# A change to a kernel

A Trainium2 kernel in raw Bass. Each change is traced through the code before it is run; then its result is given, and at the end why.

## The inputs

From the reference program:

~~~python
D_MODEL = 1024
BATCH = 1
SEQ = 512
DEPTH = 2
MEM_LEN = 256
EPS = 1e-6
ATTN_HEADS = 4
ATTN_HEAD_DIM = 64
ATTN_WIDTH = ATTN_HEADS * ATTN_HEAD_DIM
DILATED_PATTERNS = ((128, 1), (512, 4), (2048, 16))
WINDOW_BLOCK = 128
ROPE_THETA = 500000.0
ROPE_DIM = ATTN_HEAD_DIM // 4
CONV_GROUPS = 4
CONV_WIDTH = D_MODEL // 4
CONV_K = 3
GDN_HEADS = 4
GDN_HEAD_DIM = 128
GDN_WIDTH = GDN_HEADS * GDN_HEAD_DIM
GDN_CONV_K = 4
GDN_CHUNK = 64
MIX_WIDTH = ATTN_WIDTH + CONV_WIDTH + GDN_WIDTH
IN_SPLITS = (ATTN_WIDTH, ATTN_WIDTH, ATTN_WIDTH,
             CONV_WIDTH, CONV_WIDTH, CONV_WIDTH,
             GDN_WIDTH, GDN_WIDTH, GDN_WIDTH, GDN_HEADS, GDN_HEADS, GDN_WIDTH)
IN_WIDTH = 3 * ATTN_WIDTH + 3 * CONV_WIDTH + 4 * GDN_WIDTH + 2 * GDN_HEADS
XATTN_HEADS = 4
XATTN_HEAD_DIM = D_MODEL // XATTN_HEADS
XATTN_WIDTH = XATTN_HEADS * XATTN_HEAD_DIM
FFN_HIDDEN = -(-8 * D_MODEL // (3 * 256)) * 256
GRID_W = 64
CTX_LEN = 256
HEAD_DIM = 64
ROPE_THETA_2 = 10000.0
def setup_inputs(seed=0):
    out = dict(first_inputs(seed))
    for name, value in second_inputs(seed + 1).items():
        if name != "x":
            out[name + "_2"] = value
    return out
def setup_inputs(seed=0):
    import zlib
    import numpy as np
    out = dict(_drawn_inputs(seed))
    spreads = {}
    factors = {'gdn_norm': 3.819,
     'norm_xattn_pre': 2.991,
     'norm_xattn_post': 2.98,
     'norm_ffn_pre': 2.729,
     'norm_ffn_post': 3.915,
     'ctx_2': 8.0,
     'c_ctx_2': 3.63,
     'mod_b_2': 8.0,
     'norm_g_2': 8.0,
     'a_q_gain_2': 8.0,
     'a_k_gain_2': 8.0,
     'b_sink_2': 8.0,
     'c_dw_b_2': 60.599,
     'c_ln_g_2': 32.172,
     'c_ln_b_2': 64.0,
     'd_rpb_2': 169.419}
    for name, (base, spread) in spreads.items():
        noise = np.random.default_rng([zlib.crc32(name.encode()), seed]).standard_normal(out[name].shape)
        drawn = base * np.exp(spread * noise) if base else spread * noise
        out[name] = __import__('jax').numpy.asarray(drawn.astype(out[name].dtype))
    for name, factor in factors.items():
        out[name] = (out[name] * factor).astype(out[name].dtype)
    return out
~~~

## The kernel

This version passes the check below. Parts that the changes do not touch are left out, as marked.

~~~python
from contextlib import ExitStack
import numpy as np
import concourse.bass as bass
from concourse import mybir
P = 128
D = 1024
KC = D // P
S = 512
TT = S // P
M = 256
MT = M // P
DEPTH = 2
EPS = 1e-6
AH, AD = 4, 64
GH, GD = 4, 128
# ... lines 16 to 18 left out
FH = 2816
FC = FH // P
# ... lines 21 to 23 left out
CC = 4
# ... lines 25 to 27 left out
RAW, SPLIT = 3, 2
UNROLL = RAW * SPLIT
# ... lines 30 to 33 left out
def in_jobs():
    jobs = []
    for h in range(GH):
        jobs += [(f"gk{h}", GKK + P * h, P), (f"gq{h}", GQ + P * h, P), (f"gv{h}", GV + P * h, P)]
    jobs.insert(3, ("ab", GA, 2 * GH))
    for c in range(2):
        jobs += [(f"aq{c}", AQ + P * c, P), (f"ak{c}", AK + P * c, P), (f"av{c}", AV + P * c, P)]
    for c in range(2):
        jobs += [(f"cg{c}", CG + P * c, P), (f"cx{c}", CX + P * c, P), (f"cb{c}", CB + P * c, P)]
    jobs += [(f"gg{h}", GG + P * h, P) for h in range(GH)]
    return jobs
# ... lines 45 to 83 left out
def packed_weights(inputs):
# ... lines 85 to 91 left out
    tiles = blocks.reshape(-1, KC, P, P).transpose(0, 2, 1, 3)
# ... lines 93 to 126 left out
def packed_params(inputs):
    c = param_columns()
    out = np.zeros((P, c.n), np.float32)
    def put(name, a):
        at, width = c[name]
# ... lines 132 to 171 left out
def constants():
# ... lines 173 to 175 left out
    def put(name, a):
        at, width = c[name]
# ... lines 178 to 225 left out
class Book:
    def __init__(self, known=None):
        self.known = known
        self.marks, self.count, self.jobs, self.tiles = {}, {}, {}, 0
        self.uses, self.next_bank, self.held = [0] * BANKS, 0, set()
        self.sem = None
# ... lines 232 to 234 left out
    def done(self, name, *key, by=1):
        self.count[name] = self.count.get(name, 0) + by
        self.mark((name, *key), name, self.count[name])
        return self.sem(name), by
    def loaded(self, name, *key):
        return self.done(name, *key, by=16)
    def when(self, *event):
        name, value = self.known.marks[event] if self.known else ("start", 1)
        if name == "bank_free":
            n, use = self.known.jobs[value]
            name, value = f"bank_free{n}", use + 1
        return self.sem(name), value
    def claim(self, pe, banks, *key, hold=False):
        n = self.next_bank
        while n in self.held:
            n = (n + 1) % BANKS
        self.next_bank = (n + 1) % BANKS
        assert key not in self.jobs, key
        self.jobs[key] = n, self.uses[n]
        if self.uses[n]:
            pe.wait_ge(self.sem(f"bank_free{n}"), self.uses[n])
        self.uses[n] += 1
        if hold:
            self.held.add(n)
        return banks[n]
    def release(self, *key):
        self.held.discard(self.jobs[key][0])
    def filled(self, *key):
        return self.done("bank_filled", *key)
    def bank(self, eng, banks, *key):
        eng.wait_ge(*self.when("bank_filled", *key))
        return banks[self.known.jobs[key][0] if self.known else 0]
    def freed(self, *key, also=None):
        n = self.known.jobs[key][0] if self.known else 0
        if also:
            self.mark(also, "bank_free", key)
        return self.sem(f"bank_free{n}"), 1
    def tile_used(self, *key):
        self.tiles += 1
        if key:
            self.mark(("bank_filled", *key), "w_used", self.tiles)
        return self.sem("w_used"), 1
def build(nc, dram, out, book, stop=None):
    f32, f32r, i32 = mybir.dt.float32, mybir.dt.float32r, mybir.dt.int32
    ALU, ACT, AX = mybir.AluOpType, mybir.ActivationFunctionType, mybir.AxisListType
    done, loaded, when = book.done, book.loaded, book.when
# ... lines 281 to 283 left out
    def sem(name):
        if name not in sems:
            sems[name] = ctx.enter_context(nc.semaphore(name))
        return sems[name]
    book.sem = sem
    def sb(stack, name, shape, dt=f32):
        return stack.enter_context(nc.sbuf_tensor(name, shape, dt))
    with ctx:
        hT = sb(ctx, "hT", [P, KC, S])
        w_raw = sb(ctx, "w_raw", [P, RAW, KC * P])
        w_hi = sb(ctx, "w_hi", [P, SPLIT, KC * P], f32r)
# ... lines 295 to 298 left out
        rstd = sb(ctx, "rstd", [P, S])
        mod = sb(ctx, "mod", [P, DEPTH, 3 * KC, 2])
        mod_sum = sb(ctx, "mod_sum", [P, 2, P])
        mod_gain = sb(ctx, "mod_gain", [P, 2, KC])
        cond = sb(ctx, "cond", [P, KC, 2])
        col = sb(ctx, "col", [P, 256])
        with ExitStack() as a1:
            a_hi = sb(a1, "a_hi", [P, KC, S], f32r)
            a_lo = sb(a1, "a_lo", [P, KC, S], f32r)
# ... lines 308 to 312 left out
            mod_raw = sb(a1, "mod_raw", [P, 2, KC * P])
# ... lines 314 to 330 left out
        with ExitStack() as u1:
            g_qkv = sb(u1, "g_qkv", [P, 12, S])
            g_gate = sb(u1, "g_gate", [P, GH, S])
            with ExitStack() as u1a:
# ... lines 335 to 338 left out
                s_buf = sb(u1a, "s_buf", [P, 3, S])
# ... lines 340 to 355 left out
        with ExitStack() as u2:
# ... lines 357 to 359 left out
            y_x = sb(u2, "y_x", [P, KC, S])
# ... lines 361 to 392 left out
        banks = [ctx.enter_context(nc.psum_tensor(f"bank{i}", [P, 512], f32)) for i in range(BANKS)]
# ... lines 394 to 396 left out
        def G(name, c):
            return par[:, pc[name][0] + c:pc[name][0] + c + 1]
        def head(ap, h):
            return ap[:, P * h:P * h + P]
        ones, ident = C("ones"), C("ident")
        filled, freed = book.filled, book.freed
        def claim(pe, *key, hold=False):
            return book.claim(pe, banks, *key, hold=hold)
        def bank(eng, *key):
            return book.bank(eng, banks, *key)
        tiles = book.known.tiles if book.known else UNROLL * 2
        turns = tiles // UNROLL
        def load_tile(sp, t, slot, first):
            if not first:
                sp.wait_ge(sem("w_split"), t - (RAW - 1))
            sp.dma_start(w_raw[:, slot, :], dram["w_tiles"][t]).then_inc(sem(f"w_loaded{slot}"), 16)
        def load_weights(sp):
            for t in range(RAW):
                load_tile(sp, t, t, True)
            with sp.Fori(1, tiles // RAW, 1) as n:
                for s in range(RAW):
                    load_tile(sp, n * RAW + s, s, False)
            for t in range(RAW * (tiles // RAW), tiles):
                load_tile(sp, t, t % RAW, False)
        def wait_tile(eng, t, uses, raw, first):
            eng.wait_ge(sem(f"w_loaded{raw}"), 16 * uses)
            if not first:
                eng.wait_ge(sem("w_used"), t - (SPLIT - 1))
        def split_tile(pool, t, uses, raw, slot, first, rounded=False):
            if not rounded:
                wait_tile(pool, t, uses, raw, first)
                zero = C("zero").broadcast_to([P, KC * P])
                nc.gpsimd.tensor_tensor(w_hi[:, slot, :], w_raw[:, raw, :], zero, ALU.add)\
                  .then_inc(sem("w_rounded"), 1)
            pool.wait_ge(sem("w_rounded"), t + 1)
            nc.gpsimd.tensor_tensor(w_lo[:, slot, :], w_raw[:, raw, :], w_hi[:, slot, :].bitcast(f32),
                                    ALU.subtract).then_inc(sem("w_split"), 1)
        def split_range(pool, start, end, rounded=False):
            head_end, tail = min(-(-start // UNROLL) * UNROLL, end), end // UNROLL * UNROLL
            if start == 0:
                head_end = UNROLL
            for t in [*range(start, head_end)]:
                split_tile(pool, t, t // RAW + 1, t % RAW, t % SPLIT, t < SPLIT, rounded)
            if head_end < tail:
                with pool.Fori(head_end // UNROLL, tail // UNROLL, 1) as n:
                    for s in range(UNROLL):
                        split_tile(pool, n * UNROLL + s, n * SPLIT + s // RAW + 1, s % RAW, s % SPLIT, False, rounded)
            for t in range(max(head_end, tail), end):
                split_tile(pool, t, t // RAW + 1, t % RAW, t % SPLIT, False, rounded)
        def split_weights(pool):
            pool.wait_ge(*when("params", 1))
            start = 0
            for l in range(DEPTH):
                kv = first_tile("w_xkv", l)
                split_range(pool, start, kv)
                split_range(pool, kv, kv + 2 * KC, rounded=True)
                start = kv + 2 * KC
            split_range(pool, start, max(tiles, start))
        def round_tile_act(act, t):
            wait_tile(act, t, t // RAW + 1, t % RAW, False)
            act.activation(w_hi[:, t % SPLIT, :], w_raw[:, t % RAW, :], ACT.Copy).then_inc(sem("w_rounded"), 1)
        blocks = [0]
        def product(pe, *args, **options):
            for _ in product_steps(pe, *args, **options):
                pass
        def product_steps(pe, key, inputs, kc=KC, width=P, need=None):
            outs = [claim(pe, name, *key, hold=True) for name, _, _, _ in inputs]
            for k in range(kc):
                t, b = divmod(blocks[0], KC)
                if b == 0:
                    pe.wait_ge(sem("w_split"), t + 1)
                if need:
                    for event in need(k):
                        pe.wait_ge(*when(*event))
                wh = w_hi[:, t % SPLIT, b * P:b * P + width]
                wl = w_lo[:, t % SPLIT, b * P:b * P + width]
                for i, (name, hi, lo, n) in enumerate(inputs):
                    o = outs[i][:width, :n]
                    pe.matmul(o, wh, hi[:, k, :n], start=k == 0, stop=False)
                    pe.matmul(o, wh, lo[:, k, :n], start=False, stop=False)
                    mm = pe.matmul(o, wl, hi[:, k, :n], start=False, stop=k == kc - 1)
                    last = i == len(inputs) - 1
                    if k == kc - 1 and not last:
                        mm.then_inc(*filled(name, *key))
                if b == KC - 1:
                    mm.then_inc(*book.tile_used(*((name, *key) if k == kc - 1 else ())))
                elif k == kc - 1:
                    mm.then_inc(*filled(name, *key))
                blocks[0] += 1
                if k == kc - 1:
                    for name, _, _, _ in inputs:
                        book.release(name, *key)
                yield
# ... lines 490 to 494 left out
        def high_act(act, key, gain, src, hi, n, sources, c):
            act.wait_ge(*when(*sources(c)))
            act.activation(hi[:, c, :n], src[:, c, :n], ACT.Copy, scale=G(gain, c)).then_inc(*done("hi", *key, c))
        def squares_act(act, key, src, n, wait=None):
# ... lines 499 to 504 left out
        def rms_act(act, key, n, scale=1.0 / D):
            b = bank(act, "ssq", *key)
            act.activation(col[:, 0:n // P], b[:, 0:n // P], ACT.Sqrt, bias=C("eps"), scale=scale)\
               .then_inc(*freed("ssq", *key, also=("rms", *key)))
        def rstd_act(act, key, n):
            b = bank(act, "rstd", *key)
            act.activation(rstd[:, :n], b[:, :n], ACT.Copy).then_inc(*freed("rstd", *key, also=("rstd_in", *key)))
# ... lines 512 to 520 left out
        def spread_dve(dve, key, n):
            m = n // P
            dve.wait_ge(*when("rms", *key))
# ... lines 524 to 538 left out
        def post_norm_act(act, key, y, between=None, rms=True):
            for c in range(KC):
                if between:
                    between(c)
                b = bank(act, "y", *key, c)
                act.activation(y[:, c, :], b[:, :], ACT.Copy).then_inc(*freed("y", *key, c, also=("y_in", *key, c)))
                act.wait_ge(*when("y_in", *key, c))
                if c >= 2:
                    act.wait_ge(*when("sq_added", *key, c - 2))
                act.activation(sq[:, c % 2, :], y[:, c, :], ACT.Square).then_inc(*done("sq", *key, c))
            if rms:
                rms_act(act, key, S)
# ... lines 551 to 563 left out
        def post_scale_dve(dve, key, gain, y, b, c):
            dve.scalar_tensor_tensor(out=y[:, c, :], in0=y[:, c, :], scalar=G(gain, c), in1=b[:, :],
                                     op0=ALU.mult, op1=ALU.mult)\
               .then_inc(*(freed("rstd", *key, also=("y_normed", *key, c)) if c == KC - 1
# ... lines 568 to 576 left out
        def split_act(act, src, c, key, n=S, hi=None):
            act.activation((a_hi if hi is None else hi)[:, c, :n], src, ACT.Copy).then_inc(*done("hi", *key, c))
        def split_dve(dve, src, c, key, n=S, hi=None, lo=None):
# ... lines 580 to 585 left out
        def att_scores_pe(pe, key, u, unit):
            for i, (k0, nk, mms, _) in enumerate(unit["parts"]):
# ... lines 588 to 590 left out
                mm.then_inc(*filled("s", *key, u, i))
        def att_turn_pe(pe, key, u, unit, s):
            pe.wait_ge(*when("p", *key, u))
            c = 0
            for i, (k0, nk, _, _) in enumerate(unit["parts"]):
# ... lines 596 to 599 left out
                mm.then_inc(*filled("pt", *key, u, i))
        def att_values_pe(pe, key, units, us, pt, vt):
# ... lines 602 to 614 left out
            for o in range(len(vt(0, head_no))):
                b = claim(pe, "o", *key, us[-1], o)
                for n, kt in enumerate(order):
                    lo, hi = spans[kt]
                    v = vt(kt, head_no)[o]
                    mm = pe.matmul(b[:v.shape[-1], lo - base:hi - base], v, pt[:, kt, lo - base:hi - base],
                                   start=n == 0, stop=n == len(order) - 1, skip_group_check=True)
                mm.then_inc(*filled("o", *key, us[-1], o))
        def head_end(units, u):
# ... lines 624 to 630 stand in the diff
            pending = None
            for u in range(len(units) + ahead + 1):
# ... lines 633 to 639 stand in the diff
                v = u - ahead
                if 0 <= v < len(units):
                    att_turn_pe(pe, key, v, units[v], s)
                    if head_end(units, v):
                        pending = v
            if fill:
                for _ in fill:
# ... lines 647 to 653 stand in the diff
                if u >= ns:
                    dve.wait_ge(*when("bank_filled", "pt", *key, u - ns, len(units[u - ns]["parts"]) - 1))
                c = 0
                for i, (k0, nk, _, mask) in enumerate(parts):
                    b = bank(dve, "s", *key, u, i)
                    m = C("zero").broadcast_to([P, nk]) if mask is None else mask
                    if i:
                        dve.wait_ge(*when("s_in", *key, u, i - 1))
                    first = units[u]["sink"] if units[u].get("sink") is not None else -3.0e38
                    dve.tensor_tensor_reduce(s[:, u % ns, c:c + nk], b[:, :nk], m, 1.0,
                                             att_col(u, i - 1) if i else first, ALU.add, ALU.max,
                                             att_col(u, i))\
                       .then_inc(*freed("s", *key, u, i, also=("s_in", *key, u, i)))
                    c += nk
                dve.wait_ge(*when("s_in", *key, u, len(parts) - 1))
                if u >= 2:
                    dve.wait_ge(*when("p", *key, u - 2))
                dve.tensor_scalar(att_col(u, 2), att_col(u, len(parts) - 1), -1.0, None, ALU.mult)\
                   .then_inc(*done("max", *key, u))
            def divide(u):
                n = sum(nk for _, nk, _, _ in units[u]["parts"])
                dve.wait_ge(*when("exp", *key, u))
                if units[u].get("sink") is not None:
                    dve.tensor_tensor(att_col(u, 3), att_col(u, 3), att_col(u, 5), ALU.add)\
                       .then_inc(*done("sum_sink", *key, u))
                    dve.wait_ge(*when("sum_sink", *key, u))
                dve.reciprocal(att_col(u, 4), att_col(u, 3)).then_inc(*done("rsum", *key, u))
                dve.wait_ge(*when("rsum", *key, u))
                dve.tensor_scalar(s[:, u % ns, :n], s[:, u % ns, :n], att_col(u, 4), None, ALU.mult)\
                   .then_inc(*done("p", *key, u))
            for u in range(len(units) + 1):
                if u < len(units):
                    if before:
                        before(u)
# ... lines 688 to 693 stand in the diff
            for u in range(len(units) + ns):
                if u < len(units):
                    n = sum(nk for _, nk, _, _ in units[u]["parts"])
                    act.wait_ge(*when("max", *key, u))
                    if units[u].get("sink") is not None:
                        act.activation(att_col(u, 5), units[u]["sink"], ACT.Exp, bias=att_col(u, 2))\
                           .then_inc(*done("exp_sink", *key, u))
                    act.activation(s[:, u % ns, :n], s[:, u % ns, :n], ACT.Exp, bias=att_col(u, 2),
# ... lines 702 to 706 left out
                if 0 <= v < len(units):
                    unit = units[v]
                    for i, (k0, nk, _, _) in enumerate(unit["parts"]):
                        b = bank(act, "pt", *key, v, i)
                        base = units[group_of(units, v)[0]]["q0"]
                        q0 = unit["q0"] - base
                        act.activation(pt[:, k0 // P:(k0 + nk) // P, q0:q0 + P],
                                       b[:, :nk].rearrange("p (k q) -> p k q", q=P), ACT.Copy)\
                           .then_inc(*freed("pt", *key, v, i, also=("pt_in", *key, v, i)))
                    if head_end(units, v):
# ... lines 717 to 723 stand in the diff
        def conv_index(name):
            return int(name[2]) + {"gq": 0, "gk": 4, "gv": 8}[name[:2]]
        def att_units(l):
            units = []
            for h in range(AH):
                lo = AD * (h % 2)
                for t in range(TT):
                    q = a_qk[lo:lo + AD, 2 * (h // 2), P * t:P * t + P]
                    k = a_qk[lo:lo + AD, 2 * (h // 2) + 1, 0:P * (t + 1)]
                    units.append({"head": h, "group": h, "q0": P * t,
                                  "parts": [(0, P * (t + 1), [(q, k)], cmask[:, P * (TT - 1 - t):S])]})
            return units
        def in_product_pe(pe, l):
            for i, (name, _, width) in enumerate(JOBS):
                product(pe, (l,), [(name, a_hi, a_lo, S)], width=width,
                        need=inputs_ready(("mix", l)) if i == 0 else None)
                if i == 2:
# ... lines 741 to 752 stand in the diff
                    i = GDN.index(name)
                    x, y, w = pad[:, i % 2, :], acc[:, i % 2, :], conv_index(name) * GK
                    dve.tensor_tensor(x[:, GK - 1:GK - 1 + S], b[:, :], rstd[:, :], ALU.mult)\
                       .then_inc(*freed(name, l, also=("conv_in", l, i)))
# ... lines 757 to 759 left out
                    for j in range(GK):
                        tap = G(f"conv_gdn{l}", w + j)
# ... lines 762 to 771 left out
                elif kind in ("aq", "ak"):
                    c = int(name[2])
                    dve.scalar_tensor_tensor(out=a_qk[:, 2 * c + (kind == "ak"), :], in0=b[:, :],
                                             scalar=AD ** -0.5 if kind == "aq" else 1.0, in1=rstd[:, :],
                                             op0=ALU.mult, op1=ALU.mult)\
                       .then_inc(*freed(name, l, also=("qk_in", l, 2 * c + (kind == "ak"))))
                elif kind == "av":
                    dve.tensor_tensor(a_v[:, int(name[2]), :], b[:, :], rstd[:, :], ALU.mult)\
                       .then_inc(*freed(name, l, also=("av_in", l, int(name[2]))))
                elif kind in ("cg", "cx", "cb"):
                    j = ("cg", "cx", "cb").index(kind)
                    if j == 0 and name[2] == "1":
                        dve.wait_ge(*when("short", l, 0))
                    dve.tensor_tensor(cv_in[:, j, :], b[:, :], rstd[:, :], ALU.mult)\
# ... lines 786 to 794 stand in the diff
            dve.wait_ge(*when("silu", l, len(GDN) - 1))
            dve.tensor_tensor(x[:, GK - 1:GK - 1 + S], cv_in[:, 0, :], cv_in[:, 1, :], ALU.mult)\
               .then_inc(*done("short_in", l, c))
            dve.wait_ge(*when("short_in", l, c))
            for j in range(CK):
                tap = G(f"conv_short{l}", CK * c + j)
# ... lines 801 to 807 left out
            dve.wait_ge(*when("short_tap", l, c, CK - 1))
            dve.wait_ge(*when("cb", l, c))
            dve.tensor_tensor(tmp[:, 2 + c, :], cv_in[:, 2, :], y, ALU.mult).then_inc(*done("short", l, c))
        def in_product_act(act, l):
# ... lines 812 to 820 stand in the diff
                b = claim(pe, "swap", l, i)
                pe.matmul(b[:, :], C("rope1"), a_qk[:, i, :], start=True, stop=True).then_inc(*filled("swap", l, i))
            pe.wait_ge(*when("av_in", l, 0))
            pe.wait_ge(*when("av_in", l, 1))
            for g in range(2):
                b = claim(pe, "avt", l, g)
# ... lines 827 to 830 left out
                mm.then_inc(*filled("avt", l, g))
        def att_prep_dve(dve, l):
            dve.wait_ge(*when("rope_table", 1))
            for i in range(4):
# ... lines 835 to 841 left out
                dve.tensor_tensor(a_qk[:, i, :], a_qk[:, i, :], s_buf[:, i % 2, :], ALU.add)\
                   .then_inc(*done("roped", l, i))
            dve.wait_ge(*when("roped", l, 3))
        def att_prep_act(act, l):
            act.dma_start(cmask[:, :], dram["count_mask"]).then_inc(*loaded("cmask", l))
            for g in range(2):
                b = bank(act, "avt", l, g)
                act.activation(a_vt[:, 2 * g:2 * g + 2, :], b[:, :].rearrange("p (t n) -> p t n", t=2), ACT.Copy)\
                   .then_inc(*freed("avt", l, g, also=("avt_in", l, g)))
        def att_take_act(l):
            def take(act, u):
                h = u // TT
                b = bank(act, "o", "att", l, u, 0)
                act.activation(tmp[AD * (h % 2):AD * (h % 2) + AD, h // 2, :], b[0:AD, :], ACT.Copy)\
                   .then_inc(*freed("o", "att", l, u, 0, also=("att_out", l, h)))
            return take
        def ssq_pe(pe, key, n):
# ... lines 859 to 862 left out
            mm.then_inc(*filled("ssq", *key))
        def rstd_pe(pe, key, n):
            pe.wait_ge(*when("spread", *key))
            b = claim(pe, "rstd", *key)
            pe.matmul(b[:, :n], ones, spread[:, :n], start=True, stop=True).then_inc(*filled("rstd", *key))
# ... lines 868 to 880 left out
        def gdn_pe(pe, l):
            b = claim(pe, "l2", l)
            for i in range(2 * GH):
# ... lines 884 to 889 left out
                mm.then_inc(*(filled("l2", l) if i == 2 * GH - 1 else done("l2_mm", l, i)))
# ... lines 891 to 894 left out
            mm.then_inc(*filled("abt", l))
# ... lines 896 to 898 left out
            pe.matmul(b[:, NH:2 * NH], ones, cols(GL), start=True, stop=True).then_inc(*filled("decay", l))
            for n in range(TT):
                for w, name in enumerate(ROWS):
                    pe.wait_ge(*when("diag", l, n, w))
                    b = claim(pe, "row", l, n, w)
                    pe.matmul(b[:, :], ones, (spread if w % 2 == 0 else sqacc)[:, :], start=True, stop=True)\
                      .then_inc(*filled("row", l, n, w))
            for n in range(TT):
# ... lines 907 to 913 left out
                mm.then_inc(*filled("kk", l, n))
# ... lines 915 to 917 left out
                mm.then_inc(*filled("kq", l, n))
                for name, j in (("kt", 1), ("vt", 2)):
# ... lines 920 to 922 left out
                    mm.then_inc(*filled(name, l, n))
            for n in range(TT):
# ... lines 925 to 928 left out
                mm.then_inc(*filled("x1", l, n))
            for s in range(1, 7):
                for n in range(TT):
# ... lines 932 to 937 left out
                    mm.then_inc(*filled("y", l, s, n))
                for n in range(TT):
                    pe.wait_ge(*when("y_in", l, s, n))
                    pe.wait_ge(*when("xt", l, s - 1, n))
                    if s < 6:
# ... lines 943 to 946 left out
                        mm.then_inc(*filled("px", l, s, n))
# ... lines 948 to 951 left out
                    mm.then_inc(*filled("pxt", l, s, n))
            for n in range(TT):
                tok = slice(P * n, P * n + P)
                st = state[:, (n - 1) % 2, :]
                if n:
# ... lines 957 to 960 left out
                    mm.then_inc(*filled("ks", l, n))
# ... lines 962 to 969 left out
                mm.then_inc(*filled("vn", l, n))
# ... lines 971 to 1273 left out
        ROPED = ["ak", "bk"] + [f"{x}q{c}" for x in "ab" for c in range(CC)]
# ... lines 1275 to 1386 left out
        GATE_STEPS = KC
# ... lines 1388 to 1398 left out
        def even_gate_take_act(act, u):
            c, rest = divmod(u + 1, GATE_STEPS)
# ... lines 1401 to 1438 left out
        def odd_in_act(act):
            for name, _, _, with_ctx in OJ:
                c, kind = int(name[2]), name[:2]
# ... lines 1442 to 1558 left out
        def bias_dve(dve, h):
# ... lines 1560 to 1563 left out
            dve.tensor_tensor(x, x, col_mask[:, None, :].broadcast_to([P, ROWS15 - 1, GW]), ALU.add)\
               .then_inc(*done("bias", h))
            dve.wait_ge(*when("bias", h))
# ... lines 1567 to 1586 left out
        def second_pe(pe):
# ... lines 1588 to 1591 left out
            attention_pe(pe, ("even",), even_units(), e_s, e_pt, even_values,
                         need=[("e_roped", ROPED[-1]), ("e_kd", 1, 1, 1), ("e_vt_in", "bv", 1)],
                         fill=even_gate_steps(pe))
# ... lines 1595 to 1600 left out
            attention_pe(pe, ("odd",), odd_units(), d_s, d_pt,
                         lambda kt, h: [d_vt[:, kt, AD * h:AD * h + AD]],
                         need=[("d_vt_in", 5), ("dq", CC - 1), ("dk", CC - 1, "ctx")])
# ... lines 1604 to 1607 left out
        def second_act(act):
            act.wait_ge(*when("bank_filled", "y", "f_post", DEPTH - 1, KC - 1))
            act.dma_start(cT[:, :, :], dram["ctxT"]).then_inc(*loaded("c_in2"))
            act.dma_start(rope_t[:, :, :], dram["axial"]).then_inc(*loaded("axial"))
            act.dma_start(bmask[:, :], dram["band_mask"]).then_inc(*loaded("bmask"))
# ... lines 1613 to 1616 left out
            attention_act(act, ("even",), even_units(), e_s, e_pt, even_take(even_units()),
                          between=lambda u: even_gate_take_act(act, u))
# ... lines 1619 to 1626 left out
            act.dma_start(col_mask[:, :], dram["column_mask"]).then_inc(*loaded("col_mask"))
# ... lines 1628 to 1631 left out
            for c in range(KC):
                act.wait_ge(*when("out_ready", c))
                act.dma_start(out[:, c, :], hT[:, c, :]).then_inc(*loaded("out", c))
            act.wait_ge(*when("out", KC - 1))
        def second_dve(dve):
# ... lines 1637 to 1648 left out
            attention_dve(dve, ("odd",), odd_units(), d_s,
                          before=lambda u: bias_dve(dve, u // TT) if u % TT == 0 else None)
# ... lines 1651 to 1659 left out
            for c in range(KC):
                dve.scalar_tensor_tensor(out=hT[:, c, :], in0=hT[:, c, :], scalar=G("final_g", c), in1=b[:, :],
                                         op0=ALU.mult, op1=ALU.mult)\
                   .then_inc(*(freed("rstd", "final", also=("out_ready", c)) if c == KC - 1
# ... lines 1664 to 1671 left out
        def memory_product_pe(pe, l):
# ... lines 1673 to 1678 left out
            for g in range(4):
# ... lines 1680 to 1684 left out
                mm.then_inc(*filled("xvt", l, g))
        def memory_act(act, l):
            act.wait_ge(*when("vn_in", l, TT - 1))
            act.wait_ge(*when("bank_filled", "go", l, TT - 1))
            act.dma_start(m_in[:, :, :], dram["memT"]).then_inc(*loaded("m_in", l))
# ... lines 1690 to 1692 left out
        def memory_product_dve(dve, l):
# ... lines 1694 to 1696 left out
            for c in range(2 * KC):
                if c == 1:
                    spread_dve(dve, key, S)
                if c == 3:
                    post_apply_dve(dve, key, f"mix_post{l}", y_x)
                if c >= KC:
                    low_dve(dve, ("x", l), f"x_pre{l}", hT, a_hi, a_lo, S, c - KC)
                b = bank(dve, "kv", l, c)
                dve.tensor_tensor((xk if c < KC else xv)[:, c % KC, :], b[:, :M], rstd[:, :M], ALU.mult)\
                   .then_inc(*freed("kv", l, c, also=("kv_in", l, c)))
            sum_squares_dve(dve, ("x", l), S)
            spread_dve(dve, ("x", l), S)
# ... lines 1709 to 1717 stand in the diff
                    high_act(act, ("x", l), f"x_pre{l}", hT, a_hi, S, lambda c: ("h", "mix_post", l, c), c - KC)
            squares_act(act, ("x", l), lambda c: hT[:, c, :], S)
            memory_turn_act(act, l)
            rms_act(act, ("x", l), S)
            rstd_act(act, ("x", l), S)
        def memory_turn_act(act, l):
            for g in range(4):
                b = bank(act, "xvt", l, g)
                act.activation(xvt[:, g // 2, 4 * P * (g % 2):4 * P * (g % 2) + 4 * P], b[:, :], ACT.Copy)\
# ... lines 1727 to 1740 left out
        def x_take_act(l):
            def take(act, u):
                h = u // TT
                for o in range(2):
                    c = 2 * h + o
                    b = bank(act, "o", "x", l, u, o)
                    act.activation(tmp[:, c, :], b[:, :], ACT.Copy).then_inc(*freed("o", "x", l, u, o, also=("x_out", l, c)))
# ... lines 1748 to 1750 left out
        def ffn_pe(pe, l):
# ... lines 1752 to 1759 left out
            for c in range(KC):
                product(pe, ("f_post", l, c), [("y", f_hi, f_lo, S)], kc=FC,
                        need=inputs_ready(("hid", l)) if c == 0 else None)
# ... lines 1763 to 1787 left out
        def ffn_act(act, l):
            def silu(j):
                r = 4 * (j % 2)
                act.wait_ge(*when("gate_s", l, j))
                act.activation(tmp[:, r + 1, :], tmp[:, r, :], ACT.Silu).then_inc(*done("f_silu", l, j))
            def split(j):
                act.wait_ge(*when("hidden", l, j))
                split_act(act, tmp[:, 4 * (j % 2) + 3, :], j, ("hid", l), hi=f_hi)
            for j in range(FC):
                silu(j)
# ... lines 1798 to 1839 stand in the diff
        def rope_table_dve(dve):
            two_pi = 2 * np.pi
            part1 = 6.28125
            part2 = two_pi - part1
# ... lines 1844 to 1869 left out
        layers = range(DEPTH)
        stopped = stop is not None
        @block.tensor
        def _(pe):
            pe.wait_ge(*when("params", 1))
            pe.wait_ge(*when("cond"))
            for l in layers:
                in_product_pe(pe, l)
# ... lines 1878 to 1884 stand in the diff
                            need=inputs_ready(("out", l)) if c == 0 else None)
                    if c == 3:
                        ssq_pe(pe, ("mem", l), M)
# ... lines 1888 to 1891 left out
                attention_pe(pe, ("x", l), x_units(l), x_s, x_pt,
                             lambda kt, h: [xvt[:, kt, XD * h + P * o:XD * h + P * o + P] for o in range(2)],
                             need=[("xq_in", l, KC - 1), ("xvt_in", l, 3)])
                for c in range(KC):
                    product(pe, ("x_post", l, c), [("y", a_hi, a_lo, S)],
                            need=inputs_ready(("xo", l)) if c == 0 else None)
# ... lines 1898 to 1905 left out
        def _(sp):
            sp.dma_start(con[:, :], dram["consts"]).then_inc(*loaded("params", 0))
            sp.dma_start(par[:, :], dram["params"]).then_inc(*loaded("params", 1))
            load_weights(sp)
        @block.gpsimd
        def _(pool):
            split_weights(pool)
        @block.scalar
        def _(act):
            act.dma_start(pos[:, :], dram["positions"].broadcast_to([P, S])).then_inc(*loaded("pos"))
            act.dma_start(hT[:, :, :], dram["xT"]).then_inc(*loaded("h_in"))
            act.wait_ge(*when("params", 1))
            rope_table_act(act)
            act.activation(cond[:, :, :], par[:, pc["cond"][0]:pc["cond"][0] + 2 * KC].rearrange("p (k c) -> p k c", c=2),
                           ACT.Silu).then_inc(*done("cond"))
# ... lines 1921 to 1929 stand in the diff
                memory_product_act(act, l)
                attention_act(act, ("x", l), x_units(l), x_s, x_pt, x_take_act(l))
                post_norm_act(act, ("x_post", l), y_x)
                pre_norm_act(act, ("f", l), f"f_pre{l}", hT, a_hi, S, lambda c: ("h", "x_post", l, c))
                rstd_act(act, ("f", l), S)
                ffn_act(act, l)
                post_norm_act(act, ("f_post", l), tmp)
            if stopped:
                for c in range(KC):
                    act.wait_ge(*when("h", "f_post", DEPTH - 1, c))
                act.dma_start(out, hT[:, :, :]).then_inc(*loaded("out"))
# ... lines 1941 to 1944 left out
        def _(dve):
            rope_table_dve(dve)
            pre_norm_dve(dve, ("mix", 0), "mix_pre0", hT, a_hi, a_lo, S)
            for l in layers:
# ... lines 1949 to 1955 stand in the diff
                x_product_dve(dve, l)
                attention_dve(dve, ("x", l), x_units(l), x_s)
                for c in range(KC):
                    split_dve(dve, tmp[:, c, :], c, ("xo", l))
                between_layers_dve(dve, ("x_post", l), f"x_post{l}", y_x, ("f", l), f"f_pre{l}")
                ffn_dve(dve, l)
                between_layers_dve(dve, ("f_post", l), f"f_post{l}", tmp,
                                   ("mix", l + 1) if l + 1 < DEPTH else None, f"mix_pre{l + 1}")
# ... lines 1964 to 1971 left out
        "mod_tiles": np.ascontiguousarray(np.asarray(inputs["mod_w_2"]).reshape(DEPTH, KC, P, 3 * KC, P)
                                          .transpose(0, 3, 2, 1, 4).reshape(DEPTH, 3 * KC, P, KC * P)),
# ... lines 1974 to 1985 left out
def kernel(stop=None, **inputs):
# ... lines 1987 to 1990 left out
    def program(book):
        nc = bacc.Bacc("TRN2", target_bir_lowering=False, num_devices=1)
        dram = {name: nc.dram_tensor(name, a.shape, mybir.dt.from_np(a.dtype), kind="ExternalInput").ap()
# ... lines 1994 to 2003 left out
~~~

## The check

Each version is built for the chip and then run in the instruction-level simulator with its race detector on. The run must end, and the outputs must be finite and agree with the reference within bounds. A version can fail by a data race, a semaphore race, a deadlock, NaN or inf, wrong values, a read of memory that it has not written, or a refusal by the build. The simulator fills memory that was never written with NaN and refuses most reads of bytes that still belong to an earlier tile. The race detector takes semaphore waits and drains, with what follows from them, as order. Queue order serves between TensorE's matmuls and transposes, except in the row-tile case below; on another engine it does not order a compute instruction's write after an earlier compute instruction's read, whatever the distance. It also counts as data races, when nothing orders them, two engines on one PSUM bank and 32-partition quadrant, reads included; two matmuls from different row tiles of one tiling mode into one bank and quadrant; and two Pool instructions in which different Q7 cores both read or both write the same 16 partitions, the cores being counted from each operand's start partition. A wait on an engine's compute instruction covers its earlier compute instructions. Most reads of SBUF or PSUM bytes last written under another tensor's name are refused, padding included.

## Change 1, to the kernel above

~~~diff
--- before.py
+++ after.py
@@ -624,7 +624,7 @@
             return u == len(units) - 1 or units[u + 1]["group"] != units[u]["group"]
         def group_of(units, u):
             return [v for v in range(u + 1) if units[v]["group"] == units[u]["group"]]
-        def attention_pe(pe, key, units, s, pt, vt, need=(), fill=None):
+        def attention_pe(pe, key, units, s, pt, vt, need=(), fill=None, blocks_a_unit=1):
             for event in need:
                 pe.wait_ge(*when(*event))
             ahead = s.shape[1] - 1
@@ -633,7 +633,8 @@
                 if u < len(units):
                     att_scores_pe(pe, key, u, units[u])
                 if fill:
-                    next(fill, None)
+                    for _ in range(blocks_a_unit):
+                        next(fill, None)
                 if pending is not None:
                     att_values_pe(pe, key, units, group_of(units, pending), pt, vt)
                     pending = None
@@ -647,7 +648,7 @@
                     pass
         def att_col(u, i):
             return col[:, 16 + 8 * (u % 2) + i:17 + 8 * (u % 2) + i]
-        def attention_dve(dve, key, units, s, before=None):
+        def attention_dve(dve, key, units, s, before=None, between=None):
             ns = s.shape[1]
             def maxima(u):
                 parts = units[u]["parts"]
@@ -688,6 +689,8 @@
                     maxima(u)
                 if u:
                     divide(u - 1)
+                if between:
+                    between(u)
         def attention_act(act, key, units, s, pt, take, between=None):
             ns = s.shape[1]
             pending = None
@@ -717,7 +720,8 @@
                         pending = v
                 if between:
                     between(u)
-        JOBS = in_jobs()
+        JOBS = [job for job in in_jobs() if job[0][:2] != "gg"]
+        EARLY = (16, 19, 22, 24)
         GDN = [n for n, _, _ in JOBS if n[:2] in ("gk", "gq", "gv")]
         def g_index(name):
             return 3 * int(name[2]) + {"gq": 0, "gk": 1, "gv": 2}[name[:2]]
@@ -741,12 +745,15 @@
                     ssq_pe(pe, ("mix", l), S)
                 if i == 4:
                     rstd_pe(pe, ("mix", l), S)
+                for c, first in enumerate(EARLY):
+                    if i == min(first + 1, len(JOBS) - 1):
+                        modulation_sum_pe(pe, l, c)
         def in_product_dve(dve, l):
             for r in range(2):
                 dve.memset(pad[:, r, 0:GK - 1], 0.0).then_inc(*done("pad_zero", l, r))
             dve.wait_ge(*when("pad_zero", l, 1))
             dve.wait_ge(*when("rstd_in", "mix", l))
-            for name, _, width in JOBS:
+            for job, (name, _, width) in enumerate(JOBS):
                 b = bank(dve, name, l)
                 kind = name[:2]
                 if name in GDN:
@@ -786,9 +793,21 @@
                        .then_inc(*freed(name, l, also=(kind, l, int(name[2]))))
                     if kind == "cb":
                         short_conv_dve(dve, l, int(name[2]))
-                elif kind == "gg":
-                    dve.tensor_tensor(g_gate[:, int(name[2]), :], b[:, :], rstd[:, :], ALU.mult)\
-                       .then_inc(*freed(name, l, also=("gate_in", l, int(name[2]))))
+                if job in EARLY:
+                    modulation_sum_dve(dve, l, EARLY.index(job))
+        def gate_steps(pe, l):
+            for h in range(GH):
+                yield from product_steps(pe, (l,), [(f"gg{h}", a_hi, a_lo, S)])
+        def gate_take_dve(dve, l, u):
+            h, rest = divmod(u + 1, KC // 2)
+            if rest == 0 and 1 <= h <= GH:
+                b = bank(dve, f"gg{h - 1}", l)
+                dve.tensor_tensor(g_gate[:, h - 1, :], b[:, :], rstd[:, :], ALU.mult)\
+                   .then_inc(*freed(f"gg{h - 1}", l, also=("gate_in", l, h - 1)))
+        def gate_act(act, l):
+            for h in range(GH):
+                act.wait_ge(*when("gate_in", l, h))
+                act.activation(g_gate[:, h, :], g_gate[:, h, :], ACT.Silu).then_inc(*done("gate", l, h))
         def short_conv_dve(dve, l, c):
             x, y = pad[:, c, :], acc[:, c, :]
             dve.wait_ge(*when("cx", l, c))
@@ -812,9 +831,10 @@
             for i, name in enumerate(GDN):
                 act.wait_ge(*when("tap", l, i, GK - 1))
                 act.activation(g_qkv[:, g_index(name), :], acc[:, i % 2, :], ACT.Silu).then_inc(*done("silu", l, i))
-            for h in range(GH):
-                act.wait_ge(*when("gate_in", l, h))
-                act.activation(g_gate[:, h, :], g_gate[:, h, :], ACT.Silu).then_inc(*done("gate", l, h))
+            for c in range(len(EARLY)):
+                if c + 2 < len(EARLY):
+                    modulation_load_act(act, l, c + 2)
+                modulation_bias_act(act, l, c)
         def att_prep_pe(pe, l):
             for i in range(4):
                 pe.wait_ge(*when("qk_in", l, i))
@@ -1709,9 +1729,11 @@
         def memory_product_act(act, l):
             first = first_tile("w_xkv", l)
             key = ("mix_post", l)
-            post_norm_act(act, key, y_x, rms=False)
+            post_norm_act(act, key, y_x, rms=False,
+                          between=lambda c: round_tile_act(act, first) if c == KC - 1 else None)
             for c in range(2 * KC):
-                round_tile_act(act, first + c)
+                if c:
+                    round_tile_act(act, first + c)
                 if c == 1:
                     rms_act(act, key, S)
                 if c >= KC:
@@ -1798,42 +1820,51 @@
                 split(j)
                 modulation_act(act, l, j)
         def modulation_chunks(j):
-            return [c for c in range(3 * KC) if 2 + c * (FC - 4) // (3 * KC - 1) == j]
+            c = len(EARLY) + j - 1
+            return [c] if j >= 1 and c < 3 * KC else []
         def modulation_dve(dve, l, j):
             for c in modulation_chunks(j):
-                dve.wait_ge(*when(f"mod_in{c % 2}", l, c))
-                if c:
-                    dve.wait_ge(*when("bank_filled", "mod", l, c - 1))
-                for k in range(KC):
-                    w = mod_raw[:, c % 2, P * k:P * k + P]
-                    if k:
-                        dve.wait_ge(*when("mod_part", l, c, k - 1, 1))
-                    for i in range(2):
-                        if k == 0:
-                            op = dve.tensor_scalar(mod_sum[:, i, :], w, cond[:, k, i:i + 1], None, ALU.mult)
-                        else:
-                            op = dve.scalar_tensor_tensor(out=mod_sum[:, i, :], in0=w, scalar=cond[:, k, i:i + 1],
-                                                          in1=mod_sum[:, i, :], op0=ALU.mult, op1=ALU.add)
-                        op.then_inc(*done("mod_part", l, c, k, i))
+                modulation_sum_dve(dve, l, c)
+        def modulation_sum_dve(dve, l, c):
+            dve.wait_ge(*when(f"mod_in{c % 2}", l, c))
+            if c:
+                dve.wait_ge(*when("bank_filled", "mod", l, c - 1))
+            for k in range(KC):
+                w = mod_raw[:, c % 2, P * k:P * k + P]
+                if k:
+                    dve.wait_ge(*when("mod_part", l, c, k - 1, 1))
+                for i in range(2):
+                    if k == 0:
+                        op = dve.tensor_scalar(mod_sum[:, i, :], w, cond[:, k, i:i + 1], None, ALU.mult)
+                    else:
+                        op = dve.scalar_tensor_tensor(out=mod_sum[:, i, :], in0=w, scalar=cond[:, k, i:i + 1],
+                                                      in1=mod_sum[:, i, :], op0=ALU.mult, op1=ALU.add)
+                    op.then_inc(*done("mod_part", l, c, k, i))
         def modulation_pe(pe, l, j):
             for c in modulation_chunks(j):
-                pe.wait_ge(*when("mod_part", l, c, KC - 1, 1))
-                b = claim(pe, "mod", l, c)
-                for i in range(2):
-                    mm = pe.matmul(b[:, i:i + 1], mod_sum[:, i, :], ones[:, 0:1], start=True, stop=True)
-                mm.then_inc(*filled("mod", l, c))
+                modulation_sum_pe(pe, l, c)
+        def modulation_sum_pe(pe, l, c):
+            pe.wait_ge(*when("mod_part", l, c, KC - 1, 1))
+            b = claim(pe, "mod", l, c)
+            for i in range(2):
+                mm = pe.matmul(b[:, i:i + 1], mod_sum[:, i, :], ones[:, 0:1], start=True, stop=True)
+            mm.then_inc(*filled("mod", l, c))
         def modulation_take_act(act, l, j):
             for c in modulation_chunks(j):
-                b = bank(act, "mod", l, c)
-                act.activation(mod[:, l, c, :], b[:, 0:2], ACT.Identity, bias=G(f"mod_b{l}", c))\
-                   .then_inc(*freed("mod", l, c, also=("mod_out", l, c)))
+                modulation_bias_act(act, l, c)
+        def modulation_bias_act(act, l, c):
+            b = bank(act, "mod", l, c)
+            act.activation(mod[:, l, c, :], b[:, 0:2], ACT.Identity, bias=G(f"mod_b{l}", c))\
+               .then_inc(*freed("mod", l, c, also=("mod_out", l, c)))
+        def modulation_load_act(act, l, c):
+            if c >= 2:
+                act.wait_ge(*when("mod_part", l, c - 2, KC - 1, 1))
+            act.dma_start(mod_raw[:, c % 2, :], dram["mod_tiles"][l, c]).then_inc(*loaded(f"mod_in{c % 2}", l, c))
         def modulation_act(act, l, j):
-            if j == 2:
+            if j == 1:
                 act.wait_ge(*when("rstd_in", "f", l))
             for c in modulation_chunks(j):
-                if c >= 2:
-                    act.wait_ge(*when("mod_part", l, c - 2, KC - 1, 1))
-                act.dma_start(mod_raw[:, c % 2, :], dram["mod_tiles"][l, c]).then_inc(*loaded(f"mod_in{c % 2}", l, c))
+                modulation_load_act(act, l, c)
             modulation_take_act(act, l, j - 2)
             if j == FC - 1:
                 modulation_take_act(act, l, FC - 2)
@@ -1878,7 +1909,8 @@
                 att_prep_pe(pe, l)
                 attention_pe(pe, ("att", l), att_units(l), s_buf, p_t,
                              lambda kt, h: [a_vt[:, kt, AD * h:AD * h + AD]],
-                             need=[("roped", l, i) for i in range(4)] + [("avt_in", l, 1)])
+                             need=[("roped", l, i) for i in range(4)] + [("avt_in", l, 1)],
+                             fill=gate_steps(pe, l), blocks_a_unit=2)
                 gdn_pe(pe, l)
                 for c in range(KC):
                     product(pe, ("mix_post", l, c), [("y", a_hi, a_lo, S)],
@@ -1921,9 +1953,12 @@
             for l in layers:
                 pre_norm_act(act, ("mix", l), f"mix_pre{l}", hT, a_hi, S, h_before(l))
                 rstd_act(act, ("mix", l), S)
+                for c in range(2):
+                    modulation_load_act(act, l, c)
                 in_product_act(act, l)
                 att_prep_act(act, l)
                 attention_act(act, ("att", l), att_units(l), s_buf, p_t, att_take_act(l))
+                gate_act(act, l)
                 gdn_act(act, l)
                 memory_act(act, l)
                 memory_norm_act(act, l)
@@ -1949,7 +1984,7 @@
                 in_product_dve(dve, l)
                 att_prep_dve(dve, l)
                 dve.wait_ge(*when("cmask", l))
-                attention_dve(dve, ("att", l), att_units(l), s_buf)
+                attention_dve(dve, ("att", l), att_units(l), s_buf, between=lambda u: gate_take_dve(dve, l, u))
                 gdn_dve(dve, l)
                 pre_norm_dve(dve, ("mem", l), f"mem{l}", m_in, m_hi, m_lo, M)
                 memory_product_dve(dve, l)
~~~

### Trace

1. The diff, hunk by hunk.
- `attention_pe` gains `blocks_a_unit`; `next(fill, None)` runs that often per unit.
- `attention_dve` gains `between(u)` after `divide(u - 1)`.
- `JOBS` drops the four `gg` jobs; `EARLY = (16, 19, 22, 24)`.
- `in_product_pe` and `in_product_dve` run modulation chunks 0..3 (`mod_raw`, `mod_sum`, a bank each).
- New `gate_steps` (PE), `gate_take_dve`, `gate_act` on `g_gate`.
- `in_product_act` loses the gate Silu and gains loads 2 and 3 and biases 0..3.
- `memory_product_act` moves `round_tile_act(act, first)` into `post_norm_act`, before y bank 7 (`w_hi`, semaphore `w_rounded`).
- `modulation_chunks(j)` becomes `c = 3 + j`; the helpers are split out; the `rstd_in` wait moves from j = 2 to j = 1.
- The call sites pass the fill, load chunks 0 and 1 after `rstd_act`, and call `gate_act` after attention.

2. Job indices. gk0, gq0, gv0, ab and nine more make 0..12; aq0..av1 are 13..18; cg0, cx0, cb0 are 19..21; cg1, cx1, cb1 are 22..24. `len(JOBS)` is 25. PE takes `min(first + 1, 24)`: 17, 20, 23, 24 for chunks 0..3. DVE sums after jobs 16, 19, 22, 24. At i = 24 PE fills cb1 before it waits for `mod_part` 3, and DVE needs cb1 first, so nothing circles.

3. Can the early loads starve DVE? Loads 0 and 1 are issued before the Silu loop. Load 2 waits for `mod_part` 0, and load 3 follows bias 0, which waits for the chunk 0 bank that PE fills after job 17. The twelve Silus need only taps from jobs up to 12. `short_conv_dve` waits for the last Silu, which ACT has before these lines. Each load follows the sum that consumed its slot and its previous count, so `mod_in0` and `mod_in1` each have one load in flight. That closes.

4. Layer 1, load 0 into `mod_raw` slot 0: layer 0's reader of chunk 22 has finished, because ACT took the chunk 22 bank, which PE filled after `mod_part`. `cond` is ready for DVE, since `rstd_in` of the mix norm is a later ACT instruction than `cond`. Whether unprinted tensors share bytes with `mod_raw` is in left-out lines.

5. FFN chunks: j = 1 gives 4, j = 20 gives 23, j = 21 gives none. `modulation_take_act(j - 2)` at j = 21 takes 19, and the extra call takes 20. All of 4..23 are covered, provided the unprinted ffn calls include j = 1.

6. Gate fill. Weights stay packed by `in_jobs()` with gg last, and PE consumes tiles in that order: 25 jobs, then gg0..gg3, then `mix_post`. `s_buf` has 3 slots, so `ahead` is 2 and PE makes 19 trips. Two blocks per trip give 32 blocks in trips 0..15, and gg0 completes in trip 3. DVE takes it at u = 3 (u + 1 = 4), then at 7, 11, 15.

7. Does that take deadlock? At u = 3 DVE has done `maxima(3)` and `divide(2)`. PE reaches the fill of trip 3 after `att_turn` 0, which needs only `p` 0 from DVE's u = 1. In trip 11 the fill needs the values of trip 10, hence `pt_in` 7, which needs no DVE gate work beyond u = 10. If the turn in trip 3 reuses gg0's bank, it waits for DVE's u = 3, whose inputs are already issued. It closes. `gate_act` then waits for `gate_in` before each Silu, and this also puts the last gg reads of `a_hi` before later ACT writes.

8. Now the moved rounding. Let t = `first`, the first xkv tile; t-8..t-1 are the `mix_post` tiles, since that product runs just before the kv product and `("mix_post", l)` has 8 tiles. `between(c)` at c = 7 precedes `bank(act, "y", *key, 7)`. ACT runs `wait_tile`: `w_loaded` for the raw slot, and `w_used >= t - (SPLIT - 1)` = t-1. That count means tiles 0..t-2 are used, the last being y chunk 6. ACT already holds y chunk 6, so this is no deadlock. Slot `t % 2` was last read by tile t-2, so the `w_hi` bytes are free.

9. Who else increments `w_rounded`? Pool does, for tile t-1: after `w_used >= t-2` it adds into `w_hi` with `.then_inc(sem("w_rounded"), 1)`, then `pool.wait_ge(sem("w_rounded"), t - 1 + 1)` = t. ACT's `.then_inc(sem("w_rounded"), 1)` for tile t is meant to be number t+1.

10. Is Pool's increment number t ordered before ACT's? ACT knows that tile t-2 was used. PE used it after `w_split >= t-1`, so Pool had finished the subtract of tile t-2. Pool's rounding of tile t-1 comes after that subtract, and nothing ACT waits for includes it. The load of tile t waits in `load_tile` for `w_split >= t-2`, which is older still. No printed edge reaches Pool's work on t-1.

11. Numbers: say t = 100. Pool has split 0..98 and `w_rounded` is 99. PE works on tile 98 and ends it, `w_used` = 99. ACT may round tile 100 and raise `w_rounded` to 100 while Pool's add of tile 99 is unfinished. Pool's wait for 100 is then met by ACT's increment, and the subtract reads `w_hi` slot 1 early. The Trainium skill's GPSIMD Engine Reference says consecutive Pool instructions are no barrier between Q7 cores and that a dependency goes through a wait on the producer's semaphore; that wait no longer identifies its producer.

12. Did the old place close this? There ACT had read y bank 7 first, whose event is `w_used` = t through `tile_used`. PE reached it after `w_split >= t`, that is, after Pool's wait for `w_rounded >= t`. The move removes exactly that edge. For c >= 1 ACT's increments follow its own earlier ones while Pool's waits for t+1 onward have only ACT's increments left. On return to Pool at t+16, Pool has waited for t+16. Only the entry tile is open, once per layer.

13. Timing probably has Pool finish t-1 while PE works on t-2, so values may come out right. Ordering is what the detector judges, and two engines' increments can meet one wait. A data race on `w_hi` would be only its consequence, and both w_hi writes go to different slots. The modulation and gate parts look sound. Forecast: a semaphore race on `w_rounded` at the first xkv tile of layer 0.

Verdict before the run: it fails with a semaphore race (chance of passing: 10 in 100).

### Result

The version failed with a semaphore race.

~~~text
SemaphoreRace: Activation (I-15379) increments semaphore 140:w_rounded from 37 to 38 and is not ordered after Pool (I-14669)'s wait for it >= 37, which can be met by Pool (I-14667) (incremented it to 37) and also by this update: on hardware the wait may pass after either.
~~~

## Trying a fix

Steps 8 to 12 found this fault. In layer 0, `first` is 25 + 4 + 8 = 37: Pool's add for tile 36 makes 37, its wait for 37 guards the subtract, and Activation's moved `round_tile_act(act, first)` makes 38 unordered. The early rounding needs `w_split >= t` beforehand.

~~~diff
--- before.py
+++ after.py
@@ -455,4 +455,5 @@
         def round_tile_act(act, t):
             wait_tile(act, t, t // RAW + 1, t % RAW, False)
+            act.wait_ge(sem("w_split"), t)
             act.activation(w_hi[:, t % SPLIT, :], w_raw[:, t % RAW, :], ACT.Copy).then_inc(sem("w_rounded"), 1)
         blocks = [0]
~~~

Count t of `w_split` comes from Pool's subtract of tile t-1, which follows its wait for `w_rounded >= t`, so ACT's increment is ordered. That subtract needs only `w_used >= t-2` and its load, so the entry tile cannot deadlock; later tiles wait for a subtract whose rounding ACT already issued. The rounding stays ahead of y bank 7. The remaining risk is a second fault in the modulation or gate parts, partly in left-out lines. Chance of passing: 88 in 100.

The patched version passed the check.

The run confirms that the added wait removes the race and that the build and outputs pass; the patched version was not run on a chip. It orders more than needed: in `round_tile_act` it holds all 16 kv tiles behind Pool's subtract of the preceding tile, giving up that overlap. An ACT wait for `w_rounded` >= t would order the increment too. The early rounding stays.

## Why change 1 failed

An increment that a wait did not count is safe when ordered after that wait, or after the increments the wait counted. The first half is the message's rule; the second is how the detector judges such waits. Before the change, y bank 7 gave this order, through PE's wait on `w_split`.

On a chip, wrong data is unclear: add and subtract give each Q7 core the same partitions, while the skill's stale read concerns a different core.

The trace in hindsight. Steps 8 to 12 decided it, with step 10 showing that nothing ACT waits for covers Pool's tile t-1. The t = 100 in step 11 was illustrative.

Step 11 overreaches with "the subtract reads `w_hi` slot 1 early" on the skill's Q7 warning: that warning is about partitions a different core wrote, and here each core reads its own, so stale data is not established.

Step 13's "Pool finish t-1 while PE works on t-2" is a guess. Step 4 left aliasing of `mod_raw`, and step 5 the ffn calls, to left-out lines. The patched version keeps the modulation and gate parts, which settles those doubts for the check.

To carry over. When an engine's increment of a semaphore shared with another engine is moved ahead of a wait, check that its remaining waits still cover the other engine's last wait on that semaphore, or the increments which that wait counted, especially at the tile where the incrementing engine changes.
